# A change to a kernel

A Trainium2 kernel in raw Bass. Each change is traced through the code before it is run; then its result is given, and at the end why.

## The inputs

From the reference program:

~~~python
D_MODEL = 1024
BATCH = 1
SEQ = 128
DEPTH = 4
DEC_BATCH = 1
DEC_SEQ = 256
PAST_LEN = 128
GRID_W = 64
N_MIXERS = 3
N_A = (DEPTH + 2) // 3
N_B = (DEPTH + 1) // 3
N_C = DEPTH // 3
CHUNK = 64
EPS = 1e-6
A_INNER = 2 * D_MODEL
A_HEADS = 4
A_DH = A_INNER // A_HEADS
A_CONV = 3
A_BLK = 4
A_NBLK = A_INNER // A_BLK
B_HEADS = 4
B_DK = D_MODEL // 2
B_DV = D_MODEL
B_DKH = B_DK // B_HEADS
B_DVH = B_DV // B_HEADS
B_RANK = 16
B_TAU = 16.0
C_HEADS = 16
C_DH = D_MODEL // C_HEADS
C_WIN_H = 8
C_WIN_W = 16
kernel_name = 'bidir_mlstm_gla_natten_prefix_step'
F32 = jnp.float32
~~~

The reference program's inputs, by name, type and shape:

~~~text
x_prompt: float32 [1, 128, 1024]
x_sample: float32 [1, 256, 1024]
state_mlstm_C: float32 [1, 2, 2, 4, 512, 512]
state_mlstm_n: float32 [1, 2, 2, 4, 512]
state_mlstm_m: float32 [1, 2, 2, 4]
state_gla_S: float32 [1, 1, 2, 4, 128, 256]
cache_na_k: float32 [1, 1, 16, 128, 64]
cache_na_v: float32 [1, 1, 16, 128, 64]
c: float32 [1, 1024]
c_ctx: float32 [1024]
norm_g: float32 [4, 1024]
w_mod: float32 [4, 1024, 3072]
b_mod: float32 [4, 3072]
a_w_in: float32 [2, 1024, 4096]
a_conv_w: float32 [2, 3, 2048]
a_conv_b: float32 [2, 2048]
a_wq: float32 [2, 512, 4, 4]
a_wk: float32 [2, 512, 4, 4]
a_wv: float32 [2, 512, 4, 4]
a_w_ig: float32 [2, 2, 6144, 4]
a_b_ig: float32 [2, 2, 4]
a_w_fg: float32 [2, 2, 6144, 4]
a_b_fg: float32 [2, 2, 4]
a_out_g: float32 [2, 2048]
a_skip: float32 [2, 2048]
a_w_out: float32 [2, 2048, 1024]
b_w_in: float32 [1, 1024, 3072]
b_w_a1: float32 [1, 2, 1024, 16]
b_w_a2: float32 [1, 2, 16, 512]
b_b_a: float32 [1, 2, 512]
b_out_g: float32 [1, 1024]
b_w_out: float32 [1, 1024, 1024]
c_w_in: float32 [1, 1024, 4096]
c_q_g: float32 [1, 64]
c_k_g: float32 [1, 64]
c_rpb: float32 [1, 16, 15, 31]
c_w_out: float32 [1, 1024, 1024]
~~~

## The kernel

This version passes the check below. Parts that the changes do not touch are left out, as marked.

~~~python
from contextlib import ExitStack
import concourse.bass as bass
from concourse import mybir
from concourse.alu_op_type import AluOpType as ALU
ACT = mybir.ActivationFunctionType
F32 = mybir.dt.float32
I32 = mybir.dt.int32
AX = mybir.AxisListType.X
# ... lines 9 to 15 stand in the diff
NCTX, NLAT = 128, 256
W = NCTX + 1 + NLAT
LAT = NCTX + 1
# ... lines 19 to 23 left out
KINDS = (0, 1, 2, 0)
DEPTH = len(KINDS)
AH, ADH, AI = 4, 512, 2048
AT_ = AI // P
HT = ADH // P
BH, BDK, BDV, RANK = 4, 128, 256, 16
CH, CDH = 16, 64
# ... lines 31 to 41 left out
CHUNK = 4096
COLUMNS_LATE = ((1, 2, 3, 5), (1, 2, 3, 4, 5, 6))
COLUMNS_NOW = ((3, 5), ())
# ... lines 45 to 50 stand in the diff
            out += [(f"modcol{n - 1}", l, 0, 1)] if n in COLUMNS_LATE[l > 0] else []
            out += [(f"modrow{n}", l, 1, 1)] if n < MOD_CHUNKS else []
            out += [(f"modcol{n}", l, 0, 1)] if n in COLUMNS_NOW[l > 0] else []
        return out
    fold = [[("fold", 0, 2)]] + [[(f"fold{x}", 0, 3)] for x in range(4)]
# ... lines 56 to 64 stand in the diff
            phases += [("xm", l, 4, 16)] + (mod(0, 4, 5) if l == 0 else [])
            phases += [("z", l, 4, 16), ("gate", l, 0, 3), ("pre", l, 0, 4), ("cols", l, 0, 1)]
            for h in range(AH):
                first, second = mod(l + 1, 2 * h), mod(l + 1, 2 * h + 1)
                phases += [(f"first{h}", l, 0, 1), (f"ahead{h}", l, 0, 4)] + first
                phases += [(f"c0_{h}", l, 1, 0), (f"state{h}", l, 0, 5)] + second
                phases += [(f"rest{h}", l, 0, 9 if h < AH - 1 else 1)]
            phases += [("turned", l, 0, 4), ("out", l, 4, 8)]
        elif kind == 1:
            phases += [("q", l, 1, 4), ("k", l, 1, 4), ("la", l, 0, 10), ("v", l, 2, 6), ("g", l, 2, 8)]
            phases += [("state", l, 0, 6)] + mod(l + 1, *range(MOD_CHUNKS + 1)) + [("rms", l, 0, 4), ("out", l, 2, 8)]
        else:
            phases += [("q", l, 2, 8), ("k", l, 2, 8), ("rmsq", l, 0, 8), ("v", l, 2, 6), ("rmsk", l, 0, 8),
                       ("g", l, 2, 8), ("turn", l, 0, 2), ("knew", l, 0, 2)]
            for k in range(KD):
                phases += [(f"attn{k}", l, 0, 1)] + mod(l + 1, k)
            phases += [("out", l, 2, 8)]
    phases += [("store", 0, 0, 6)]
    for name, l, chunks, tiles in phases:
# ... lines 84 to 93 left out
def landed():
# ... lines 95 to 99 left out
LANDED = landed()
def trunk(nc, i, o):
    with ExitStack() as ctx:
        def sb(name, cols, dt=F32, rows=P, stack=ctx):
            return stack.enter_context(nc.sbuf_tensor(name, [rows, cols], dt))[:, :]
        def sem(name):
            return ctx.enter_context(nc.semaphore(name))
        acc = [ctx.enter_context(nc.psum_tensor(f"acc{b}", [P, 512], F32))[:, :] for b in range(2)]
        mix = ctx.enter_context(nc.psum_tensor("mix", [P, 6 * 512], F32))[:, :]
# ... lines 109 to 115 left out
        ones, ones_d, ones_h = (t.to_broadcast([P, P]) for t in (ones_1, ones_d1, ones_h1))
        vec = sb("vec", 4 * P)
# ... lines 118 to 122 left out
        rstd = sb("rstd", W)
        eps = sb("eps", 1)
        m0_all = sb("m0_all", 16)
# ... lines 126 to 133 stand in the diff
        def mod_col(part, k, r):
            n = (part * KD + k) * 2 + r
            return modv[:, n:n + 1]
        with ExitStack() as st:
# ... lines 138 to 147 left out
            cst = [sb(f"cst{s}", 2 * ADH, stack=st) for s in range(2)]
# ... lines 149 to 157 left out
            n0q = sb("n0q", AH * HT * 32, stack=st)
# ... lines 159 to 161 left out
            r_ab = sb("r_ab", 2 * TC, rows=64, stack=st)
            r_mf = sb("r_mf", TC, stack=st)
        r_a, r_b = r_ab[:, 0:TC], r_ab[:, TC:2 * TC]
        r_m, r_fl = r_mf[0:64, :], r_mf[64:P, :]
        nst = r_ab[0:2, 0:ADH]
# ... lines 167 to 173 stand in the diff
        wt_rows = z[0:16, 2048:3584]
        gspread = z[:, 3584:3584 + 4 * P]
        wg_cols = z[:, 5120:5120 + 768]
# ... lines 177 to 186 left out
        with ExitStack() as st:
# ... lines 188 to 204 left out
            ga2 = sb("ga2", 2 * BH * BDK, rows=RANK, stack=st)
            gha = sb("gha", 2 * W, rows=RANK, stack=st)
# ... lines 207 to 214 left out
        with ExitStack() as st:
# ... lines 216 to 232 left out
            zrow = sb("zrow", P, rows=112, stack=st)
        cq3, ck3, cv3, cg3 = v3(cq, KD), v3(ck, KD), v3(cv, NT, D), v3(cg, KD)
        cqr3, ckr3 = v3(cqr, KD), v3(ckrt, KD)
        cmix = [mix[:, e * 1024:e * 1024 + 2 * TC + P] for e in range(2)]
# ... lines 237 to 242 stand in the diff
        quad_made = sem("quad_made")
        ring_full = [sem(f"ring_full{s}") for s in range(SLOTS)]
        acc_ready = sem("acc_ready")
# ... lines 246 to 263 left out
        n0_ready = sem("n0_ready")
# ... lines 265 to 304 left out
        def tile(name, l, k=0):
            return TILE0[name, l] + k
        def moved(eng, n):
            eng.wait_ge(acc_moved[n % 2], n // 2 + 1)
        def moved_all(eng, name, l, count):
            for n in (tile(name, l, count - 1), tile(name, l, count - 2)):
                moved(eng, n)
        def done_before(eng, l):
            if l < 0:
                return
            moved_all(eng, "out", l, 8)
            if KINDS[l] == 0:
                n = AH * (A_BEFORE[l] + 1)
                eng.wait_ge(cst_out[0], 32 * n)
                eng.wait_ge(cst_out[1], 32 * n)
                eng.wait_ge(nst_out, 16 * n)
                eng.wait_ge(m_out, 32 * (A_BEFORE[l] + 1))
            elif KINDS[l] == 1:
                eng.wait_ge(gst_out, 16)
            else:
                eng.wait_ge(kv_out, 32)
        A_BEFORE = [sum(k == 0 for k in KINDS[:l]) for l in range(DEPTH)]
# ... lines 327 to 337 left out
        def turntile(l, h, e):
            return headtile(l, h, N_TURN + e) if h < AH - 1 else tile("turned", l, e)
        def rmstile(l, h):
            return tile("rms", l, h)
# ... lines 342 to 355 stand in the diff
                for e in range(2):
                    k = slice(e * dst.shape[1] // 2, (e + 1) * dst.shape[1] // 2)
                    sp.dma_start(dst[:, k], src[:, k]).then_inc(ring_full[slot], 16)
            def chunk(g, dst, src):
                if g >= 2:
                    sp.wait_ge(acc_ready, LAST_USE[g - 2] + 1)
                halves(g % 2, dst, src)
            def stream(name, l, n, w, cols_, k):
# ... lines 364 to 368 left out
                if n > 2:
                    per = LAST_USE[g0 + 1] - LAST_USE[g0]
                    with sp.Fori(0, n // 2 - 1) as it:
                        for s in range(2):
                            sp.wait_ge(acc_ready, it * (2 * per) + (LAST_USE[g0 + s] + 1))
                            halves(s, dst[s], src[:, :, bass.ds(it * (2 * cols_) + (2 + s) * cols_, cols_)])
            def mod_chunk(l, n):
                if l < DEPTH and n < MOD_CHUNKS:
# ... lines 377 to 399 stand in the diff
                        mod_chunk(0, n)
                if kind == 0:
                    j = A_BEFORE[l]
                    stream("xm", l, 4, i["a_w_in"][j, :, 0:AI], 512, KD)
                    if l == 0:
                        for n in range(4, MOD_CHUNKS):
                            mod_chunk(0, n)
                    stream("z", l, 4, i["a_w_in"][j, :, AI:2 * AI], 512, KD)
                    for h in range(AH):
                        mod_chunk(l + 1, 2 * h)
                        g = CHUNK0[f"c0_{h}", l]
                        sp.wait_ge(acc_ready, LAST_USE[g - 2] + 1)
                        for d in range(2):
                            for n in range(G):
                                sp.dma_start(
# ... lines 415 to 417 left out
                        mod_chunk(l + 1, 2 * h + 1)
                    stream("out", l, 4, i["a_w_out"][j], 256, AT_)
                elif kind == 1:
# ... lines 421 to 425 left out
                    for n in range(MOD_CHUNKS):
                        mod_chunk(l + 1, n)
                    stream("out", l, 2, i["b_w_out"][0], 512, KD)
                else:
# ... lines 430 to 432 left out
                    for n in range(MOD_CHUNKS):
                        mod_chunk(l + 1, n)
                    stream("out", l, 2, i["c_w_out"][0], 512, KD)
            for n in range(NT):
                for half in range(2):
                    moved(sp, tile("store", 0, 2 * n + half))
                dst = o["y_prompt"][0] if n == 0 else o["y_sample"][0, (n - 1) * P:n * P]
                sp.dma_start(dst, XIN[n]).then_inc(y_out, 16)
            sp.wait_ge(y_out, 16 * NT)
        @block.tensor
        def _(pe):
# ... lines 444 to 496 left out
            def transposes(n, parts):
                ps = bank(n)
                for out, src in parts:
                    ins = nc.tensor.transpose(out(ps), src, ident[0:src.shape[0], 0:src.shape[0]])
                ins.then_inc(acc_ready, 1)
            pe.wait_ge(const_made, CONSTS)
            pe.wait_ge(const_dve, 1)
# ... lines 504 to 511 stand in the diff
                    (lambda ps, e=e: ps[:, e * P:(e + 1) * P],
                     XIN[n // 2][:, (4 * (n % 2) + e) * P:(4 * (n % 2) + e + 1) * P]) for e in range(4)])
            def mod_columns(l, n):
                moved(pe, tile(f"modrow{n}", l))
# ... lines 516 to 519 left out
            def mod_part(l, n):
                if l == DEPTH:
                    return
                if n in COLUMNS_LATE[l > 0]:
                    mod_columns(l, n - 1)
                if n < MOD_CHUNKS:
                    g = CHUNK0[f"modrow{n}", l]
                    ps = bank(tile(f"modrow{n}", l))
                    pe.wait_ge(ring_full[g % 2], LANDED[g])
                    w3 = ring[g % 2][:, 0:KD * MC].rearrange("p (k n) -> p k n", k=KD)
                    for k in range(KD):
                        q = k % Q
                        ins = mm(ps[q * QR:(q + 1) * QR, 0:MC], sc[:, k * QR:(k + 1) * QR], w3[:, k, :],
                                 k < Q, k >= KD - Q)
# ... lines 534 to 539 stand in the diff
                    pe.wait_ge(sq_ready, KD * l + k + 1)
                    for n, (c0, c1) in enumerate(HALVES):
                        ins = mm(ps[n][:, 0:c1 - c0], ones_d, h3[:, k, c0:c1], k == 0, k == KD - 1)
                        if k == KD - 1:
                            ins.then_inc(acc_ready, 1)
            def fold_start(l):
                ia = A_BEFORE[l]
# ... lines 547 to 554 left out
            def fold(l, x):
                if x == 0:
                    pe.wait_ge(spread_made, A_BEFORE[l] + 1)
                    for t in range(2):
                        moved(pe, tile("fold", l, t))
# ... lines 560 to 562 left out
            def queries_keys(l, h, m):
                H = AH * A_BEFORE[l] + h
# ... lines 565 to 571 left out
                for k in range(HT):
                    r = slice(GR * k, GR * k + GR)
                    for g in range(G):
                        ins = mm(mix[GR * g:GR * g + GR, seg(k * 512, W)], bd4[r, m, g, r], xc3[r, HT * h + g, :],
# ... lines 576 to 590 left out
            def head(l, h):
                ia = A_BEFORE[l]
                H = AH * ia + h
# ... lines 594 to 596 left out
                for n in range(4):
                    r = slice(32 * n, 32 * n + 32)
                    ins = mm(mix[:, seg((2 + n) * 512, TC)],
                             ident[r, 32 * n + h:32 * n + h + 1].to_broadcast([32, P]), r_mf[r, :], True, True)
                ins.then_inc(bcast_ready, 1)
                for n in qkv_tiles(l, h):
                    moved(pe, n)
                if H >= 1:
                    pe.wait_ge(p_ready, 2 * H)
                group(mix[:, 0:P], [(ak3[:, k, 0:P], aq3[:, k, 0:P]) for k in range(HT)])
                for k in range(HT):
                    mm(mix[:, P:P + NLAT], ak3[:, k, seg(TOK[1], P)], aq3[:, k, LAT:W], k == 0, k == HT - 1)
                group(mix[:, 512:512 + NLAT], [(ak3[:, k, seg(TOK[2], P)], aq3[:, k, LAT:W]) for k in range(HT)]
                      ).then_inc(s_ready, 1)
                ps = bank(headtile(l, h, N_QN))
                pe.wait_ge(n0_ready, ia + 1)
                for k in range(HT):
                    ins = mm(ps[32 * k:32 * k + 32, 0:NLAT], n0q[:, seg(32 * (HT * h + k), 32)], aq3[:, k, LAT:W],
# ... lines 615 to 622 left out
                if 2 * h <= MOD_CHUNKS:
                    mod_part(l + 1, 2 * h)
                for d in range(2):
                    pe.wait_ge(p_ready, 2 * H + d + 1)
                    pe.wait_ge(w_ready, 2 * H + d + 1)
                    ps = mix[:, seg((2 + d) * 512, TC)]
                    mm(ps[:, 0:P], ones, pm[d][:, 0:P], True, True)
                    if d == 0:
                        moved(pe, headtile(l, h, N_QN))
                    mm(ps[:, P:TC], ones, pm[d][:, P:TC], True, False)
                    mm(ps[:, P:TC], ones, pm[d][:, TC:640], False, False)
                    mm(ps[:, P:TC], quad[:, d:d + 1].to_broadcast([P, P]), rd[d][:, P:TC], False, True
# ... lines 635 to 638 left out
                if 2 * h + 1 <= MOD_CHUNKS:
                    mod_part(l + 1, 2 * h + 1)
# ... lines 641 to 643 left out
                out = [mix[:, seg((3 + t) * 512, ADH)] for t in range(NT)]
# ... lines 645 to 655 left out
            def head_turn(l, h):
                H = AH * A_BEFORE[l] + h
                pe.wait_ge(num_moved, 2 * H + 2)
                moved(pe, headtile(l, h, N_CTX))
# ... lines 660 to 662 left out
            def mlstm(l):
                ia = A_BEFORE[l]
                linear("xm", l, 4, KD, 4, h3, W, ready=h_ready(l))
                if l == 0:
                    mod_part(0, 4)
                    mod_part(0, 5)
# ... lines 669 to 683 left out
                moved(pe, t)
# ... lines 685 to 697 left out
                for h in range(AH):
                    head(l, h)
                    if h < AH - 1:
# ... lines 701 to 703 left out
                    if h < AH - 1:
                        queries_keys(l, h + 1, 1)
                        context_keys(l, h + 1)
                linear("out", l, 4, AT_, 2, z3, W,
                       ready=lambda kk: pe.wait_ge(u_ready, AH * ia + kk // HT + 1))
            def gla(l):
# ... lines 710 to 715 left out
                for d in range(2):
                    moved(pe, tile("la", l, d))
# ... lines 718 to 736 left out
                for n, level in enumerate(range(LEVELS + 1, -1, -1)):
                    fq, fk = (fqk[level % 2][:, e * BH * TC:(e + 1) * BH * TC] for e in range(2))
                    half = (level % 2) * 3 * 512
# ... lines 740 to 746 left out
                    if level > LEVELS:
                        for m in range(2 * BH):
                            h, back = divmod(m, 2)
                            ins = mm(mix[:, seg(half + m * P, P)], fk[:, seg(h * NLAT + back * P, P)],
                                     fq[:, seg(h * NLAT + (1 - back) * P, P)], True, True)
                    else:
                        for m in range(BH * NT):
                            ins = mm(mix[:, seg(half + m * P, P)], (fk if level else gk)[:, seg(m * P, P)],
                                     fq[:, seg(m * P, P)], True, True)
                    ins.then_inc(att_ready, 1)
                    if 1 <= n <= MOD_CHUNKS + 1:
                        mod_part(l + 1, n - 1)
                pe.wait_ge(att_moved, LEVELS + 2)
                pe.wait_ge(q0_ready, 1)
                for n in range(2 * BH):
# ... lines 762 to 764 left out
                    ps = mix[:, seg((3 + n) % 6 * 512, TC)]
# ... lines 766 to 786 left out
            def natten(l):
# ... lines 788 to 816 left out
                def turn(h):
# ... lines 818 to 820 left out
                    for b in range(7):
                        ins = nc.tensor.transpose(mix[:, seg(4 * 512 + b * P, P)], cp[h % 2][:, b * P:(b + 1) * P],
                                                  ident[:, :])
                    ins.then_inc(ct_ready, 1)
                def values(k):
                    pe.wait_ge(cpt_ready, 2 * k + 2)
                    ps = bank(tile(f"attn{k}", l))
                    for e in range(2):
                        h, r = 2 * k + e, slice(64 * e, 64 * e + 64)
                        mm(ps[r, 0:P], cv3[:, 0, h * CDH:(h + 1) * CDH], cpt[e][:, 0:P], True, True)
                    for b in range(3):
                        for e in range(2):
                            hv, r = slice((2 * k + e) * CDH, (2 * k + e + 1) * CDH), slice(64 * e, 64 * e + 64)
# ... lines 834 to 839 left out
                for k in range(KD):
# ... lines 841 to 843 left out
                    if k:
                        mod_part(l + 1, k - 1)
                    turn(2 * k + 1)
                    values(k)
                mod_part(l + 1, KD - 1)
                linear("out", l, 2, KD, 4, cg3, W, ready=lambda kk: moved(pe, tile(f"attn{kk}", l)))
            moved(pe, tile("vec", 0, 1))
            for l, kind in enumerate(KINDS):
                if l == 0:
                    mod_part(0, 0)
# ... lines 854 to 862 stand in the diff
                        fold(l, h)
                [mlstm, gla, natten][kind](l)
# ... lines 865 to 870 left out
        def _(act):
            steps = [0]
            def link(ins):
                steps[0] += 1
                ins.then_inc(act_step, 1)
                act.wait_ge(act_step, steps[0])
# ... lines 877 to 879 left out
            def move(n, out, src=lambda ps: ps, func=ACT.Copy, **kw_):
                nc.scalar.activation(out, src(ready(n)), func, **kw_).then_inc(acc_moved[n % 2], 1)
            def pair_loop(t0, count, step):
                with act.Fori(0, count // 2) as it:
                    for e in range(2):
# ... lines 885 to 906 stand in the diff
                     lambda ps: ps[:, :].rearrange("p (e t) -> p e t", e=4))
            def fold_start(l):
                for t in range(2):
# ... lines 910 to 912 left out
                    move(tile("fold", l, t), wt4[:, 96 * t:96 * t + 96], lambda ps: ps[:, 384:480])
            def mod_part(l, n):
                if l == DEPTH:
                    return
                def columns(m):
                    move(tile(f"modcol{m}", l), modr[:, seg(8 * m, 8)], lambda ps: ps[:, 0:8])
                if n in COLUMNS_LATE[l > 0]:
                    columns(n - 1)
                if n < MOD_CHUNKS:
                    move(tile(f"modrow{n}", l), mst[:, :], lambda ps: ps[:, 0:MC])
                if n in COLUMNS_NOW[l > 0]:
                    columns(n)
            def norm(l):
                if l:
                    t0 = tile("out", l - 1)
                    with act.Fori(0, KD // 2) as it:
                        for e in range(2):
                            act.wait_ge(acc_moved[(t0 + e) % 2], it + ((t0 + e) // 2 + 1))
                            nc.scalar.activation(hT[:, bass.ds(it * (2 * W) + e * W, W)],
                                                 y[:, bass.ds(it * (2 * W) + e * W, W)], ACT.Square
                                                 ).then_inc(sq_ready, 1)
                else:
                    moved_all(act, "load", 0, 6)
                    for k in range(KD):
# ... lines 937 to 942 stand in the diff
                    nc.scalar.activation(h3[:, k, LAT:W], h3[:, k, LAT:W], ACT.Identity,
                                         scale=mod_col(1, k, 1), bias=mod_col(0, k, 1)).then_inc(h_lat, 1)
            def queries_keys(l, h, m):
                act.wait_ge(qk_ready, 2 * (AH * A_BEFORE[l] + h) + m + 1)
                for e in range(0, HT, 2):
                    src = mix[:, seg(e * 512, 1024)].rearrange("p (e n) -> p e n", e=2)[:, :, 0:W]
                    nc.scalar.activation((ak3 if m else aq3)[:, e:e + 2, :], src, ACT.Copy,
                                         scale=1.0 if m else ADH ** -0.5).then_inc(qk_moved, 1)
            def values(l, h):
                for e in range(NT):
                    move(qkv_tiles(l, h)[e], vtok3[:, e, :])
            def context_keys(l, h):
                move(qkv_tiles(l, h)[NT], ktok[:, :])
            def head(l, h):
                ia = A_BEFORE[l]
                H = AH * ia + h
                act.wait_ge(bcast_ready, H + 1)
                for d in range(2):
                    nc.scalar.activation(wi[d][:, :], mix[:, seg((2 + d) * 512 + P, NLAT)], ACT.Exp, scale=-1.0,
                                         bias=m0_all[:, (ia * 2 + d) * AH + h:(ia * 2 + d) * AH + h + 1])
                    nc.scalar.copy(fl[d][:, :], mix[:, seg((4 + d) * 512, TC)]).then_inc(w_ready, 1)
# ... lines 964 to 967 left out
                for q in range(4):
                    if q == 2 and 2 * h <= MOD_CHUNKS:
                        mod_part(l + 1, 2 * h)
                    if 2 * H + q // 2:
                        act.wait_ge(cst_out[q % 2], 16 * (2 * H + q // 2))
                    for e in range(2):
                        move(headtile(l, h, N_ST + 2 * q + e), cst[q % 2][:, e * ADH:(e + 1) * ADH])
# ... lines 975 to 978 left out
                move(headtile(l, h, N_N), nst[:, :], lambda ps: ps[0:2, :])
                for e in range(HT):
                    v = V_SKIP + ia * AT_ + HT * h + e
                    ins = nc.scalar.mul(xc3[:, HT * h + e, :], xc3[:, HT * h + e, :], vec[:, v:v + 1])
                ins.then_inc(sk_ready, 1)
                if 2 * h + 1 <= MOD_CHUNKS:
                    mod_part(l + 1, 2 * h + 1)
            def head_norm(l, h):
                act.wait_ge(var_ready, AH * A_BEFORE[l] + h + 1)
                nc.scalar.activation(hstd, mvar[:, 1::2], ACT.Sqrt, bias=eps[:, 0:1]).then_inc(std_ready, 1)
            def mlstm(l):
                ia = A_BEFORE[l]
                pair_loop(tile("xm", l), AT_, lambda it, e, ps: nc.scalar.copy(
                    xm[:, bass.ds(it * (2 * (W + 2)) + (e * (W + 2) + 1), W)], ps[:, 0:W]))
                if l == 0:
                    mod_part(0, 4)
                    mod_part(0, 5)
                t0 = tile("z", l)
                with act.Fori(0, AT_ // 2) as it:
                    for e in range(2):
                        act.wait_ge(acc_ready, it * 2 + (t0 + e + 1))
                        nc.scalar.activation(z[:, bass.ds(it * (2 * W) + e * W, W)], acc[(t0 + e) % 2][:, 0:W],
                                             ACT.Silu).then_inc(acc_moved[(t0 + e) % 2], 1)
                        act.wait_ge(conv_step, it * 6 + 3 * (AT_ * ia + e + 1))
                        tmp = xc[:, bass.ds(it * (2 * W) + e * W, W)]
                        nc.scalar.activation(tmp, tmp, ACT.Silu).then_inc(xc_ready, 1)
# ... lines 1005 to 1007 left out
                move(tile("gate", l, 0), grow[:, P:TC], lambda ps: ps[:, LAT:W])
                move(tile("gate", l, 1), r_ig, lambda ps: ps[0:64, 0:TC], ACT.Identity, bias=rowp[:, ia:ia + 1])
                move(tile("gate", l, 2), r_x, lambda ps: ps[0:64, 0:TC], ACT.Identity, bias=rowp[:, 2 + ia:3 + ia])
                moved(act, tile("gate", l, 2))
# ... lines 1012 to 1021 left out
                move(tile("cols", l), cols[:, :], lambda ps: ps[:, 0:256])
                for h in range(AH):
                    head(l, h)
                    head_norm(l, h)
                    if h < AH - 1:
# ... lines 1027 to 1031 left out
            def both_sequences(n, out, **kw_):
                ps = ready(n)
                nc.scalar.activation(out[:, 0:P], ps[:, 0:P], ACT.Identity, **kw_)
                move(n, out[:, P:TC], lambda ps: ps[:, LAT:W], ACT.Identity, **kw_)
            def token_values(l, v3_, first=0, end=6):
                for n in range(first, end):
                    move(tile("v", l, n), v3_[:, n % NT, (n // NT) * 512:(n // NT + 1) * 512])
            def gate_path(l, t):
                pair_loop(tile("g", l), KD, lambda it, e, ps: nc.scalar.activation(
                    t[:, bass.ds(it * (2 * W) + e * W, W)], ps[:, 0:W], ACT.Silu))
            def gla(l):
# ... lines 1043 to 1046 left out
                for d in range(2):
                    move(tile("la", l, d), gha[:, d * W:(d + 1) * W], lambda ps: ps[0:RANK, 0:W])
                for n in range(2 * BH):
                    both_sequences(tile("la", l, 2 + n), dx[0][:, n * TC:(n + 1) * TC], bias=vec[:, V_BA + n:V_BA + n + 1])
# ... lines 1051 to 1059 left out
                def states():
                    for n in range(2):
                        move(tile("state", l, n), kft[:, n * 512:(n + 1) * 512])
                    for n in range(4):
                        move(tile("state", l, 2 + n), gst[:, n * 512:(n + 1) * 512])
                for n, level in enumerate(range(LEVELS + 1, 0, -1)):
                    tc = BH * (NLAT if level > LEVELS else TC)
                    half = 2 ** (level - 1)
                    fq, fk, df, db = (t[level % 2][:, e * BH * TC:e * BH * TC + tc].rearrange(
                        "p (b s t) -> p b s t", s=2, t=half) for t in (fqk, dx) for e in range(2))
# ... lines 1070 to 1080 left out
                    if n >= 2:
                        mod_part(l + 1, n - 2)
                mod_part(l + 1, MOD_CHUNKS)
# ... lines 1084 to 1087 left out
                for n in range(2 * BH):
                    act.wait_ge(o_ready, n + 1)
                    nc.scalar.copy(go3[:, n, :], mix[:, seg((3 + n) % 6 * 512, TC)]).then_inc(o_moved, 1)
# ... lines 1091 to 1098 left out
            def rms(l, h):
                if h:
                    act.wait_ge(ub_ready, h)
                move(rmstile(l, h), rstd[:, 0:TC], lambda ps: ps[:, 0:TC], ACT.Sqrt, bias=eps[:, 0:1])
            def natten(l):
# ... lines 1104 to 1114 left out
                for k in range(KD):
                    move(tile("rmsq", l, k), cqr3[:, k, :], lambda ps: ps[:, 0:W], ACT.Sqrt, bias=eps[:, 0:1])
# ... lines 1117 to 1119 left out
                for k in range(KD):
                    move(tile("rmsk", l, k), ckr3[:, k, :], lambda ps: ps[:, 0:W], ACT.Sqrt, bias=eps[:, 0:1])
                gate_path(l, cg)
                for n in range(2):
                    move(tile("turn", l, n), ckc[:, n * 512:(n + 1) * 512])
                for n in range(2):
                    move(tile("knew", l, n), knt[:, n * 512:(n + 1) * 512])
# ... lines 1127 to 1135 left out
                def turned(h):
                    act.wait_ge(ct_ready, h + 1)
                    nc.scalar.copy(cpt[h % 2], mix[:, seg(4 * 512, 896)]).then_inc(cpt_ready, 1)
                for h in range(CH):
# ... lines 1140 to 1142 left out
                    if h >= 3 and h % 2:
                        mod_part(l + 1, h // 2 - 1)
                turned(CH - 1)
            for l, kind in enumerate(KINDS):
# ... lines 1147 to 1155 stand in the diff
            done_before(act, DEPTH - 1)
            for n in range(2 * NT):
                move(tile("store", 0, n), XIN[n // 2][:, (n % 2) * 512:(n % 2 + 1) * 512])
        @block.vector
        def _(dve):
            steps = [0]
            def link(ins):
                steps[0] += 1
                ins.then_inc(dve_step, 1)
                dve.wait_ge(dve_step, steps[0])
            tt = nc.vector.tensor_tensor
            stt = nc.vector.scalar_tensor_tensor
            for t, x in ((vrow[:, :], 0.0), (rowp[:, :], 0.0), (eps[:, :], EPS), (ones_1, 1.0),
# ... lines 1169 to 1175 left out
            def mod_bias(l, first, end):
                for n in (end // 4 - 2, end // 4 - 1):
                    moved(dve, tile(f"modcol{n}", l))
                return tt(modv[:, 2 * first:2 * end].rearrange("p (c r) -> p c r", r=2),
                          modr[:, 2 * first:2 * end].rearrange("p (c r) -> p c r", r=2),
                          vec[:, V_BMOD + 24 * l + first:V_BMOD + 24 * l + end].unsqueeze(2
                                                                                 ).to_broadcast([P, end - first, 2]), ALU.add)
            def mod_vectors(l):
                if l:
                    dve.wait_ge(h_lat, KD * l)
                    moved_all(dve, "out", l - 1, 8)
                link(mod_bias(l, 0, 3 * KD if l else 2 * KD))
# ... lines 1188 to 1198 stand in the diff
                        tt(h3[:, k, :], y3[:, k, :], inv, ALU.mult).then_inc(hraw_ready, 1)
                    if k:
                        dve.wait_ge(hraw_ready, KD * l + k)
                        nc.vector.tensor_scalar(h3[:, k - 1, 0:P], h3[:, k - 1, 0:P], mod_col(1, k - 1, 0),
                                                mod_col(0, k - 1, 0), ALU.mult, ALU.add).then_inc(h_ctx, 1)
# ... lines 1204 to 1214 left out
            def block_diagonal(l, h):
                w5 = wt4.rearrange("p (m o f) -> p m f o", m=3, o=4)
                for m in range(3):
                    ins = tt(bd4[:, m].rearrange("p e (b o) -> p e b o", o=4),
                             w5[:, m, HT * h:HT * h + HT, :].unsqueeze(2).to_broadcast([P, HT, 32, 4]),
                             mask4.unsqueeze(1).unsqueeze(3).to_broadcast([P, HT, 32, 4]), ALU.mult)
                ins.then_inc(bd_ready, 1)
            def prepare(l):
# ... lines 1223 to 1227 left out
                for x in range(4):
                    ins = nc.vector.tensor_copy(
                        gspread[:, seg(x * P, P)].rearrange("p (b y) -> p b y", y=4),
                        ident.rearrange("p (b y) -> p b y", y=4)[:, :, x:x + 1].to_broadcast([P, P // 4, 4]))
                ins.then_inc(spread_made, 1)
                for q in range(Q):
                    r = slice(q * QR, q * QR + 16)
                    ins = nc.vector.tensor_copy(gsel[r, :].rearrange("p (n c) -> p n c", c=32)[:, :, 0:AH],
                                                ident[r, r].rearrange("p (n c) -> p n c", c=AH))
                ins.then_inc(gsel_ready, 1)
# ... lines 1238 to 1248 stand in the diff
                    out = g_ if x == 0 and m != 1 else rd[n % 2][:, 0:256].rearrange("p (f n) -> p f n", n=16)
                    dve.wait_ge(acc_ready, t + 1)
                    tt(out, acc[t % 2][:, 0:256].rearrange("p (f n) -> p f n", n=16),
                       w5[:, m, :, x].unsqueeze(2).to_broadcast([P, AT_, 16]), ALU.mult).then_inc(acc_moved[t % 2], 1)
                    if x or m == 1:
                        moved(dve, t)
                        ins = tt(g_, g_, out, ALU.add)
# ... lines 1256 to 1261 stand in the diff
                with dve.Fori(0, AT_ // 2) as it:
                    for e in range(2):
                        def x(shift):
                            return xm[:, bass.ds(it * (2 * (W + 2)) + (e * (W + 2) + shift), W)]
                        def w(row):
                            return vec[:, bass.ds(it * 2 + (row + e), 1)]
# ... lines 1268 to 1276 left out
            DIRS = ((0, slice(0, AH)), (1, slice(32, 32 + AH)))
            def gate_rows(l):
                ia = A_BEFORE[l]
# ... lines 1280 to 1282 left out
                nc.vector.memset(r_keep[0:AH, P:P + 1], 0.0)
                nc.vector.memset(r_keep[32:32 + AH, P - 1:P], 0.0)
# ... lines 1285 to 1305 left out
            def head(l, h):
                ia = A_BEFORE[l]
                H = AH * ia + h
                moved(dve, tile("cols", l))
                dve.wait_ge(bcast_ready, H + 1)
                for d, mask in enumerate((mask_f, mask_b)):
                    dve.wait_ge(w_ready, 2 * H + d + 1)
                    m = mix[:, seg((2 + d) * 512, TC)]
# ... lines 1314 to 1324 left out
                for d in range(2):
                    dve.wait_ge(x_ready, 2 * H + d + 1)
                    tt(pm[d][:, 0:TC], pm[d][:, 0:TC], mix[:, 0:TC], ALU.mult)
                    tt(pm[d][:, TC:640], pm[d][:, TC:640], mix[:, 512:512 + NLAT], ALU.mult).then_inc(p_ready, 1)
                for d in range(2):
                    dve.wait_ge(den_ready, 2 * H + d + 1)
                    ins = stt(fl[d][:, :], mix[:, seg((2 + d) * 512, TC)], -1.0, fl[d][:, :], ALU.mult, ALU.max)
                link(ins)
                for d in range(2):
                    ins = tt(rd[d][:, :], mix[:, seg((2 + d) * 512, TC)], fl[d][:, :], ALU.max)
                link(ins)
                for d in range(2):
                    link(nc.vector.reciprocal(rd[d][:, :], rd[d][:, :]))
                    link(tt(wi[d][:, :], wi[d][:, :], rd[d][:, P:TC], ALU.mult))
                    tt(qs3[d], aq3[:, :, LAT:W], wi[d].unsqueeze(1).to_broadcast([P, HT, NLAT]), ALU.mult
                       ).then_inc(qs_ready, 1)
                dve.wait_ge(p_ready, 2 * H + 2)
                for d in range(2):
                    tt(pm[d][:, 0:P], pm[d][:, 0:P], rd[d][:, 0:P], ALU.mult)
                    both = pm[d][:, P:640].rearrange("p (s t) -> p s t", s=2)
                    ins = tt(both, both, rd[d][:, P:TC].unsqueeze(1).to_broadcast([P, 2, NLAT]), ALU.mult)
                link(ins)
                tt(pm[0][:, :], pm[0][:, :], pm[1][:, :], ALU.add).then_inc(a_ready, 1)
                if h < AH - 1:
                    block_diagonal(l, h + 1)
                c = headtile(l, h, N_CTX)
                src = [acc[c % 2], mix[:, seg(4 * 512, ADH)], mix[:, seg(5 * 512, ADH)]]
# ... lines 1352 to 1363 left out
                link(nc.vector.reciprocal(hstd, hstd))
# ... lines 1365 to 1369 left out
                for e in range(HT):
                    v = V_OG + ia * AT_ + HT * h + e
                    t = turntile(l, h, e)
                    dve.wait_ge(acc_ready, t + 1)
                    stt(xc3[:, HT * h + e, :], acc[t % 2][:, 0:W], vec[:, v:v + 1], xc3[:, HT * h + e, :],
                        ALU.mult, ALU.add).then_inc(acc_moved[t % 2], 1)
                for e in (HT - 2, HT - 1):
                    moved(dve, turntile(l, h, e))
                zh = z3[:, HT * h:HT * h + HT, :]
                tt(zh, zh, xc3[:, HT * h:HT * h + HT, :], ALU.mult).then_inc(u_ready, 1)
            def mlstm(l):
# ... lines 1381 to 1385 left out
                for h in range(AH):
                    head(l, h)
            def gla(l):
# ... lines 1389 to 1410 left out
                for d in range(2):
                    end = 0 if d else P - 1
                    ins = tt(kf[:, d * 512:(d + 1) * 512].rearrange("p (h t) -> p h t", h=BH),
                             gb4[:, d, :, end:end + 1].to_broadcast([P, BH, P]), gb4[:, d, :, 0:P], ALU.subtract)
                ins.then_inc(kd_ready, 1)
                def distance(n, level):
# ... lines 1417 to 1419 left out
                    for d in range(2):
# ... lines 1421 to 1427 left out
                        ins = tt(dx[level % 2][:, d * BH * TC:d * BH * TC + tc].rearrange("p (b t) -> p b t", t=size),
                                 src, src[:, :, mid:mid + 1].to_broadcast([P, tc // size, size]), ALU.subtract)
                    ins.then_inc(dist_ready, 1)
                def attention(n, level):
# ... lines 1432 to 1434 left out
                    half = (level % 2) * 3 * 512
                    if level > LEVELS:
                        ins = copy(gax, mix[:, seg(half, 2 * BH * P)])
                    elif level == LEVELS:
                        ins = copy(gat, mix[:, seg(half, BH * TC)])
                    else:
                        ins = nc.vector.copy_predicated(
                            gat.rearrange("p (n t) -> p n t", t=P),
                            gmask[:, level * P:(level + 1) * P].unsqueeze(1).to_broadcast([P, BH * NT, P]),
                            mix[:, seg(half, BH * TC)].rearrange("p (n t) -> p n t", t=P))
# ... lines 1445 to 1469 left out
                for h in range(BH):
                    moved(dve, rmstile(l, h))
                    link(nc.vector.reciprocal(rstd[:, 0:TC], rstd[:, 0:TC]))
                    for e in range(2):
                        n = 2 * h + e
                        ins = stt(go3[:, n, :], go3[:, n, :], vec[:, V_BOG + n:V_BOG + n + 1], rstd[:, 0:TC],
# ... lines 1476 to 1481 left out
            def natten(l):
                done_before(dve, l - 1)
                link(nc.vector.memset(hones, 0.0))
                nc.vector.memset(hones[0:CDH, 0:CDH], 1.0 / CDH)
                link(nc.vector.memset(hones[CDH:P, CDH:P], 1.0 / CDH))
                nc.vector.tensor_scalar(cqg, vec[:, V_QG:V_QG + 1], CDH ** -0.5, None, ALU.mult).then_inc(hones_ready, 1)
                dve.wait_ge(hones_ready, 1)
                for name, x3, r3, gain in (("rmsq", cq3, cqr3, cqg), ("rmsk", ck3, ckr3, vec[:, V_KG:V_KG + 1])):
                    for k in range(KD):
                        moved(dve, tile(name, l, k))
                        link(nc.vector.reciprocal(r3[:, k, :], r3[:, k, :]))
# ... lines 1493 to 1504 left out
                def normalise(h):
                    st_ = cst_[h % 2]
                    dve.wait_ge(cx_ready, h + 1)
                    link(nc.vector.reciprocal(st_[:, 3:6], st_[:, 3:6]))
# ... lines 1509 to 1531 left out
            for l, kind in enumerate(KINDS):
# ... lines 1533 to 1535 left out
                norm(l)
# ... lines 1537 to 1541 left out
        def _(pool):
            steps = [0]
            def link(ins):
                steps[0] += 1
                ins.then_inc(pool_step, 1)
                pool.wait_ge(pool_step, steps[0])
# ... lines 1548 to 1552 left out
            def mlstm(l):
                ia = A_BEFORE[l]
# ... lines 1555 to 1572 left out
                for d in range(2):
                    col = 0 if d else P - 1
                    pool.dma_start(o["new_m"][0, j, d].rearrange("(h x) -> h x", x=1),
                                   r_b[32 * d:32 * d + AH, col:col + 1]).then_inc(m_out, 16)
                moved(pool, tile("cols", l))
                for h in range(AH):
                    moved(pool, qkv_tiles(l, h)[NT])
# ... lines 1580 to 1582 left out
                    for q in range(4):
                        for e in range(2):
                            moved(pool, headtile(l, h, N_ST + 2 * q + e))
                        dst = o["new_C"][0, j, q // 2, h].rearrange("(k p) n -> p k n", p=P)
                        pool.dma_start(dst[:, 2 * (q % 2):2 * (q % 2) + 2, :],
                                       cst[q % 2].rearrange("p (k n) -> p k n", k=2)).then_inc(cst_out[q % 2], 16)
                    moved(pool, headtile(l, h, N_N))
                    pool.dma_start(o["new_n"][0, j, :, h], nst[:, :]).then_inc(nst_out, 16)
            def gla(l):
# ... lines 1592 to 1598 left out
                for n, level in enumerate(range(LEVELS + 1, 0, -1)):
# ... lines 1600 to 1606 left out
                    if n == 2:
                        for m in range(2, 6):
                            moved(pool, tile("state", l, m))
# ... lines 1610 to 1671 left out
~~~

## The check

Each version is built for the chip and then run in the instruction-level simulator with its race detector on. The run must end, and the outputs must be finite and agree with the reference within bounds. A version can fail by a data race, a semaphore race, a deadlock, NaN or inf, wrong values, a read of memory that it has not written, or a refusal by the build. The simulator fills memory that was never written with NaN and refuses most reads of bytes that still belong to an earlier tile.

## Change 1, to the kernel above

~~~diff
--- before.py
+++ after.py
@@ -9,7 +9,8 @@
 P = 128
 D = 1024
 CONSTS = 1
-VECTORS = 30
+VECTORS = 6
+VECTORS_LATE = 24
 LATE = 7
 FOLD_IN = 7
 KD = D // P
@@ -45,6 +46,7 @@
 def plan():
     chunk0, tile0, last_use, c, t = {}, {}, [], 0, 0
     phases = [("vec", 0, 0, 2), ("load", 0, 0, 6)]
+    late = [("late", 0, 0, 2)]
     def mod(l, *parts):
         out = []
         for n in parts if l < DEPTH else ():
@@ -56,9 +58,10 @@
     for l, kind in enumerate(KINDS):
         folds = [[(name, l, *counts) for name, *counts in part] for part in fold]
         if l == 0:
-            phases += mod(0, 0) + folds[0] + folds[1] + mod(0, 1) + folds[2] + mod(0, 2) + folds[3]
-            phases += mod(0, 3) + folds[4]
-        phases += [("norm", l, 0, 2)]
+            phases += mod(0, 0) + folds[0] + folds[1] + mod(0, 1) + folds[2] + late + [("norm", l, 0, 2)]
+            phases += mod(0, 2) + folds[3] + mod(0, 3) + folds[4]
+        else:
+            phases += [("norm", l, 0, 2)]
         if kind == 0:
             if l:
                 phases += sum(folds, [])
@@ -126,8 +129,9 @@
         rowp = sb("rowp", 6, rows=64)
         V_NORM, V_BMOD = 0, 32
         V_CW, V_CB = P, P + 96
-        V_OG, V_SKIP, V_BOG, V_CTX, V_C, V_BA, V_QG, V_KG = (2 * P + x for x in (0, 32, 64, 72, 80, 88, 96, 97))
+        V_OG, V_SKIP, V_BOG, V_BA, V_QG, V_KG = (2 * P + x for x in (0, 32, 64, 88, 96, 97))
         V_N0 = 3 * P
+        V_CTX, V_C = 4 * P, 4 * P + KD
         def v3(t, n, w=W):
             return t[:, 0:n * w].rearrange("p (n w) -> p n w", w=w)
         y3, h3 = v3(y, KD), v3(hT, KD)
@@ -167,7 +171,7 @@
         gfold = kw[0]
         grow = kw[1][:, 0:TC]
         gsel = kw[1][:, TC:TC + P]
-        vrow = cst[0][:, 0:4 * P]
+        vrow = cst[0][:, 0:5 * P]
         r_ig, r_x, r_t = (t[0:64, 0:TC] for t in (pm[0], pm[1], fl[0]))
         r_keep, r_ones, r_ws = (t[0:64, 0:TC] for t in (fl[1], rd[0], rd[1]))
         wg_rows = z[0:48, 0:2048]
@@ -237,6 +241,7 @@
         cb4 = cb.rearrange("p (q h k) -> p q h k", q=2, h=CH)
         rpb_rows = nc.dram_tensor("rpb_rows", (112, P), F32, kind="Internal").ap()
         vec_in, x_in = sem("vec_in"), sem("x_in")
+        vec_late = sem("vec_late")
         late_in = sem("late_in")
         const_made = sem("const_made")
         const_dve = sem("const_dve")
@@ -342,14 +347,14 @@
         def seg(col0, n=None):
             return slice(col0, col0 + n)
         block = ctx.enter_context(nc.Block())
-        def rows(eng, r0, w):
+        def rows(eng, r0, w, landed=vec_in):
             n = 1
             for x in w.shape:
                 n *= x
             b, r = divmod(r0, P)
             flat = w.rearrange(" ".join("abcde"[:len(w.shape)]) + " -> (" + " ".join("abcde"[:len(w.shape)]) + ")")
             eng.dma_start(vrow[r:r + n // P, b * P:(b + 1) * P], flat.rearrange("(r c) -> r c", c=P)
-                          ).then_inc(vec_in, 16)
+                          ).then_inc(landed, 16)
         @block.sync
         def _(sp):
             def halves(slot, dst, src):
@@ -377,23 +382,24 @@
                     g = CHUNK0[f"modrow{n}", l]
                     chunk(g, ring[g % 2][:, 0:KD * MC].rearrange("p (k n) -> p k n", k=KD),
                           i["w_mod"][l].rearrange("(k p) n -> p k n", p=P)[:, :, n * MC:(n + 1) * MC])
-            for n in range(2):
-                mod_chunk(0, n)
+            mod_chunk(0, 0)
             for n in range(NT):
                 src = i["x_prompt"][0] if n == 0 else i["x_sample"][0, (n - 1) * P:n * P]
                 sp.dma_start(XIN[n], src).then_inc(x_in, 16)
+            mod_chunk(0, 1)
             sp.wait_ge(const_dve, 1)
-            rows(sp, V_SKIP, i["a_skip"])
-            rows(sp, V_BOG, i["b_out_g"])
-            rows(sp, V_BA, i["b_b_a"])
+            rows(sp, V_OG, i["a_out_g"], vec_late)
+            rows(sp, V_SKIP, i["a_skip"], vec_late)
+            rows(sp, V_BOG, i["b_out_g"], vec_late)
+            rows(sp, V_BA, i["b_b_a"], vec_late)
             for g in range(G):
                 for k in range(HT):
                     sp.dma_start(vrow[k:64:HT, seg(V_N0 + g * GR, GR)],
                                  i["state_mlstm_n"].rearrange("a j d h (g k p) -> g k (a j d h) p", g=G, k=HT)[g, k]
-                                 ).then_inc(vec_in, 16)
+                                 ).then_inc(vec_late, 16)
             for r0, g in ((V_QG, i["c_q_g"]), (V_KG, i["c_k_g"])):
                 for half in range(2):
-                    sp.dma_start(vrow[r0 - 2 * P:r0 - 2 * P + 1, seg(2 * P + half * CDH, CDH)], g).then_inc(vec_in, 16)
+                    sp.dma_start(vrow[r0 - 2 * P:r0 - 2 * P + 1, seg(2 * P + half * CDH, CDH)], g).then_inc(vec_late, 16)
             for l, kind in enumerate(KINDS):
                 if l == 0:
                     for n in range(2, 4):
@@ -504,8 +510,8 @@
             pe.wait_ge(quad_made, 1)
             pe.wait_ge(vec_in, 16 * VECTORS)
             transposes(tile("vec", 0, 0), [(lambda ps, n=n: ps[:, n * P:(n + 1) * P], vrow[:, n * P:(n + 1) * P])
-                                           for n in range(4)])
-            transposes(tile("vec", 0, 1), [(lambda ps: ps[:, 0:P], vrow[:, 2 * P:3 * P])])
+                                           for n in range(2)])
+            transposes(tile("vec", 0, 1), [(lambda ps: ps[:, 0:2 * KD], vrow[0:2 * KD, 4 * P:5 * P])])
             pe.wait_ge(x_in, 16 * NT)
             for n in range(2 * NT):
                 transposes(tile("load", 0, n), [
@@ -534,6 +540,10 @@
                     ins.then_inc(acc_ready, 1)
                 if n in COLUMNS_NOW[l > 0]:
                     mod_columns(l, n)
+            def late_vectors():
+                pe.wait_ge(vec_late, 16 * VECTORS_LATE)
+                for n in range(2):
+                    transposes(tile("late", 0, n), [(lambda ps: ps[:, 0:P], vrow[:, (2 + n) * P:(3 + n) * P])])
             def norm(l):
                 ps = [bank(tile("norm", l, n)) for n in range(2)]
                 for k in range(KD):
@@ -854,9 +864,13 @@
                     fold_start(0)
                     for h in range(AH):
                         fold(0, h)
+                        if h == 1:
+                            late_vectors()
+                            norm(0)
                         if h < AH - 1:
                             mod_part(0, h + 1)
-                norm(l)
+                else:
+                    norm(l)
                 if kind == 0 and l:
                     fold_start(l)
                     for h in range(AH):
@@ -885,22 +899,21 @@
                         act.wait_ge(acc_ready, it * 2 + (t0 + e + 1))
                         step(it, e, acc[(t0 + e) % 2]).then_inc(acc_moved[(t0 + e) % 2], 1)
             act.wait_ge(const_dve, 1)
+            rows(act, V_CTX, i["c_ctx"])
+            rows(act, V_C, i["c"])
             rows(act, V_NORM, i["norm_g"])
             rows(act, V_BMOD, i["b_mod"])
             rows(act, V_CW, i["a_conv_w"])
             rows(act, V_CB, i["a_conv_b"])
-            rows(act, V_OG, i["a_out_g"])
-            rows(act, V_CTX, i["c_ctx"])
-            rows(act, V_C, i["c"])
             act.dma_start(m0_all[:, :], i["state_mlstm_m"].rearrange("a j d h -> a (j d h)").to_broadcast([P, 16])
                           ).then_inc(late_in, 16)
             for n, w in enumerate((i["a_b_ig"], i["a_b_fg"], i["state_mlstm_m"][0])):
                 for d in range(2):
                     act.dma_start(rowp[32 * d:32 * d + AH, 2 * n:2 * n + 2], w[:, d].rearrange("j h -> h j"),
                                   allow_slow_non_contiguous=True).then_inc(late_in, 16)
-            move(tile("vec", 0, 0), vec[:, :])
+            move(tile("vec", 0, 0), vec[:, 0:2 * P], lambda ps: ps[:, 0:2 * P])
             move(tile("vec", 0, 1), sc.rearrange("p (k r) -> p r k", r=QR)[:, 0:2, :],
-                 lambda ps: ps[:, V_CTX - 2 * P:V_CTX - 2 * P + 16].rearrange("p (r k) -> p r k", r=2), ACT.Silu)
+                 lambda ps: ps[:, 0:2 * KD].rearrange("p (r k) -> p r k", r=2), ACT.Silu)
             for n in range(2 * NT):
                 k0 = 4 * (n % 2)
                 move(tile("load", 0, n), y3[:, k0:k0 + 4, seg(TOK[n // 2], P)],
@@ -937,6 +950,7 @@
                         nc.scalar.activation(h3[:, k, :], y3[:, k, :], ACT.Square).then_inc(sq_ready, 1)
                 for n, (c0, c1) in enumerate(HALVES):
                     move(tile("norm", l, n), rstd[:, c0:c1], lambda ps: ps[:, 0:c1 - c0], ACT.Sqrt, bias=eps[:, 0:1])
+            def norm_scale(l):
                 act.wait_ge(mod_ready, l + 1)
                 for k in range(KD):
                     act.wait_ge(hraw_ready, KD * l + k + 1)
@@ -1147,9 +1161,15 @@
                 if l == 0:
                     mod_part(0, 0)
                     fold_start(0)
-                    for n in range(1, 4):
+                    mod_part(0, 1)
+                    for n in range(2):
+                        move(tile("late", 0, n), vec[:, seg((2 + n) * P, P)], lambda ps: ps[:, 0:P])
+                    norm(0)
+                    for n in range(2, 4):
                         mod_part(0, n)
-                norm(l)
+                else:
+                    norm(l)
+                norm_scale(l)
                 if kind == 0 and l:
                     fold_start(l)
                 [mlstm, gla, natten][kind](l)
@@ -1188,11 +1208,14 @@
                 scale = modv[:, 16:32].rearrange("p (k r) -> p k r", r=2)
                 stt(scale, scale, 1.0, vec[:, V_NORM + 8 * l:V_NORM + 8 * l + 8].unsqueeze(2).to_broadcast([P, KD, 2]),
                     ALU.add, ALU.mult).then_inc(mod_ready, 1)
-            def norm(l):
+            def inverse(l):
                 for n in range(2):
                     moved(dve, tile("norm", l, n))
+                link(nc.vector.reciprocal(mix[:, 0:W], rstd[:, :]))
+            def norm(l):
+                if l:
+                    inverse(l)
                 inv = mix[:, 0:W]
-                link(nc.vector.reciprocal(inv, rstd[:, :]))
                 dve.wait_ge(mod_ready, l + 1)
                 for k in range(KD + 1):
                     if k < KD:
@@ -1238,11 +1261,10 @@
                 dve.wait_ge(mask_ready, A_BEFORE[l] + 1)
                 for t in range(2):
                     moved(dve, tile("fold", l, t))
-                n0 = vec[:, seg(V_N0 + 32 * A_BEFORE[l], 32)].rearrange("p (d n) -> p n d", d=2)
-                nc.vector.tensor_copy(n0q.rearrange("p (n x d) -> p n x d", x=16, d=2),
-                                      n0.unsqueeze(2).to_broadcast([P, AH * HT, 16, 2])).then_inc(n0_ready, 1)
                 w5 = wt4.rearrange("p (m o f) -> p m f o", m=3, o=4)
                 for n in range(12):
+                    if n == 6 and l == 0:
+                        inverse(0)
                     x, m = divmod(n, 3)
                     t = tile(f"fold{x}", l, m)
                     g_ = g4[:, :, m // 2, :]
@@ -1256,6 +1278,12 @@
                         if n < 11:
                             link(ins)
                 ins.then_inc(gfold_ready, 1)
+                if l == 0:
+                    for n in range(2):
+                        moved(dve, tile("late", 0, n))
+                n0 = vec[:, seg(V_N0 + 32 * A_BEFORE[l], 32)].rearrange("p (d n) -> p n d", d=2)
+                nc.vector.tensor_copy(n0q.rearrange("p (n x d) -> p n x d", x=16, d=2),
+                                      n0.unsqueeze(2).to_broadcast([P, AH * HT, 16, 2])).then_inc(n0_ready, 1)
             def conv(l):
                 ia = A_BEFORE[l]
                 t0 = tile("xm", l)
~~~

### Trace

1. The diff, hunk by hunk.
- Constants: `VECTORS` goes 30 to 6; `VECTORS_LATE = 24` is new.
- `plan()`: a `late` phase of 2 tiles. For layer 0, `late` and `norm` move between fold1 and `mod(0, 2)`.
- `V_CTX, V_C` move to block 4 of a row buffer, rows 0 and 8; `vrow` widens to 5P columns of `cst[0]`.
- New semaphore `vec_late`; `rows` takes the semaphore as an argument.
- SP: x loads stand between mod chunks 0 and 1; 24 DMAs signal `vec_late`.
- PE: vec tile 0 has 2 transposes, vec tile 1 has one 16-row transpose; `late_vectors` is new; `norm(0)` follows fold 1.
- ACT: DMA list reordered, `vec` moves changed, `norm` split into `norm` and `norm_scale`, late moves added.
- DVE: `inverse` split from `norm`, called at `n == 6` of the fold; the `n0q` copy goes after `gfold_ready`.

2. Are the two DMA totals right? `vec_in`: ACT issues V_CTX, V_C, V_NORM, V_BMOD, V_CW, V_CB, which is 6. `vec_late`: V_OG, V_SKIP, V_BOG, V_BA give 4, the `G` by `HT` loop gives G*4, and QG/KG give 4. The old total was 30 = 7 (ACT) + 3 + 4G + 4, so G = 4. Late is then 4 + 16 + 4 = 24. Both full counts, 96 and 384, are waited for, and the Trainium skill's DMA page says only the full 16 per DMA means the data landed. The counts agree.

3. Do the widened rows fit and get initialised? `cst{s}` has 2*ADH = 1024 columns and `vrow` takes 640. DVE memsets `vrow[:, :]`, which follows the new width, and both issuing engines wait `const_dve` first. `rows(act, V_CTX, ...)`: divmod(512, 128) = (4, 0), rows 0..7; V_C = 520 gives (4, 8), rows 8..15. No overlap with blocks 0 to 3. Whether another view uses cst[0] columns 512:640 would stand in left-out lines; none is printed. The first printed overwrite of `cst[0]` is ACT's state move in `head`, far behind the late tiles.

4. Is the small transpose right? Input `vrow[0:16, 4P:5P]` is [16, 128], identity `ident[0:16, 0:16]`, output `ps[:, 0:16]`. ACT reads `ps[:, 0:2 * KD]`, exactly the 16 columns written, as (r k) with r=0 ctx and r=1 c. The old read was of columns 72:88 in the same order, so `sc` receives the same values. Vec tile 0 writes and reads only columns 0:256.

5. Tile numbers for layer 0. vec 0,1; load 2..7; modrow0 8; fold 9,10; fold0 11..13; modcol0 14, modrow1 15; fold1 16..18; late 19,20; norm 21,22; modcol1 23, modrow2 24; fold2 25..27; modcol2 28, modrow3 29, modcol3 30; fold3 31..33. PE issues: mod_part 0, fold_start, fold 0, mod_part 1, fold 1, late, norm, mod_part 2, fold 2, mod_part 3, fold 3. This matches number by number. ACT takes 8, 9, 10, 14, 15, 19, 20, 21, 22, 23, 24, 28, 29, 30; DVE takes 11..13, 16..18, 25..27, 31..33. All numbers are covered once. Later tiles shift by 2, so their parity in `acc` is unchanged.

6. Can the engines wait on each other? PE late waits `vec_late`, whose DMAs SP issues with no wait except `const_dve`; chunks 0 and 1 need none. Tiles 19 and 20 reuse accumulators freed by DVE's 17 and 18, which come at n=4,5. ACT then moves 19, 20, squares h3 after the load tiles, and raises `sq_ready`; PE norm waits 1..8 of these. ACT moves 21, 22. DVE at n=6 waits for 21 and 22, that is acc_moved[1] >= 11 and acc_moved[0] >= 12; its earlier tiles are done. PE goes to 23, which needs 21 moved, and 25 needs 23 moved by ACT, which no longer waits for DVE there because `mod_ready` is in `norm_scale`. Had `mod_ready` stayed in `norm`, ACT would have stopped before modcol2; the split removes that cycle. SP chunk 2 waits for modrow0's use, chunk 3 for modrow1's; both precede.

7. Does `mod_bias(0, 0, 16)` still see all four column tiles? It waits for modcol2 (28) and modcol3 (30), both even. modcol1 is 23, odd, so those waits do not name it. PE takes tile 25's accumulator only after 23 moved, and DVE waits acc_ready >= 26 in fold2. The helper `bank` itself is left out, but the acc reuse rule needs this wait, and the order was of the same kind with 19 and 21. Closed through PE.

8. Does the inverse survive from n=6 to the norm multiply? `inverse` writes `mix[:, 0:W]`, 385 fp32 = 1540 bytes, within one 2 KiB bank. The shown fold reads `acc[t % 2]` and writes `g_` or `rd`; mod parts use `acc` tiles. PE's first shown `mix` writes are in queries_keys, whose inputs come after the normalised h. The bodies at 547 to 562 are partly left out; their tiles are consumed from `acc`. `link` makes DVE wait for completion, so the later same-engine reads are ordered, as the Trainium skill's VectorE page requires of a read after a write. `rstd` has no other writer in this stretch.

9. Is h3 safe with its squares made early? ACT writes squares after the loads; PE reads them for 21, 22; DVE overwrites h3 in `norm(0)` after `inverse` saw those moved, hence after PE's last read. `norm_scale` waits `hraw_ready`. For l > 0, DVE calls `inverse(l)` inside `norm`, and ACT calls both parts back to back, so order is preserved.

10. Who writes late `vec` columns before each reader? Tiles 19 and 20 fill 256:384 and 384:512. `n0` reads 384 + 32*ia after `moved` for both when l == 0. ACT's own V_SKIP reads and DVE's V_OG reads come after acc_ready of tile 22 or later, and PE reached 21 and 22 only after 19 and 20 moved. V_BA, V_BOG, V_QG, V_KG are read in layers 1 and 2. `n0_ready` is raised once per mLSTM layer, and PE waits for it in `head` with `ia + 1`. At layer 3 the copy stands after the fold in the same queue, so its overwrite is only later than before.

11. Weighing. No fault has been found. The riskiest new access is the early reciprocal into `mix[:, 0:W]` read much later; `link` and the absence of a printed `mix` writer before the xm phase close it. What remains is the left-out lines: views on cst[0] beyond column 512, and the PE fold bodies. The forecast is that the check passes.

Verdict before the run: it passes the check (chance of passing: 87 in 100).

### Result

The version passed the check. It also gave the right result on a Trainium2 chip.

## Why change 1 passed

A near version failed with a data race:

~~~text
RaceCondition: Single-core race (core 0)
READ(cst0) without proper synchronization with prior op WRITE(cst0) that updates vec_late to 16, but this READ only waited on vec_late >= 0. The prior op is SDMA packets on HWDGE queue of SP (qSPDynamicHW) engines 0,1,2,3,4,5,6,7,8,9,10,11,12,13,14,15 (#7 on engine 0).
Prior Instruction I-60 :  SP DMACopy wait:S[const_dve]>=1 out=[dt.float32@cst0_set+256:[[1024, 32], [1, 128]]] in=[dt.float32@in_a_out_g_set:[[128, 32], [1, 128]]] queue=qSPDynamicHW mode=Copy oob_is_err=True cce_op=AluOpType.bypass single_packet=False ant_dge_precooked=True  update:S[vec_late]+=16
[cut]
~~~

From that version to this one:

~~~diff
--- before.py
+++ after.py
@@ -130,6 +130,7 @@
         V_NORM, V_BMOD = 0, 32
         V_CW, V_CB = P, P + 96
-        V_OG, V_SKIP, V_BOG, V_CTX, V_C, V_BA, V_QG, V_KG = (2 * P + x for x in (0, 32, 64, 72, 80, 88, 96, 97))
+        V_OG, V_SKIP, V_BOG, V_BA, V_QG, V_KG = (2 * P + x for x in (0, 32, 64, 88, 96, 97))
         V_N0 = 3 * P
+        V_CTX, V_C = 4 * P, 4 * P + KD
         def v3(t, n, w=W):
             return t[:, 0:n * w].rearrange("p (n w) -> p n w", w=w)
@@ -171,5 +172,5 @@
         grow = kw[1][:, 0:TC]
         gsel = kw[1][:, TC:TC + P]
-        vrow = cst[0][:, 0:4 * P]
+        vrow = cst[0][:, 0:5 * P]
         r_ig, r_x, r_t = (t[0:64, 0:TC] for t in (pm[0], pm[1], fl[0]))
         r_keep, r_ones, r_ws = (t[0:64, 0:TC] for t in (fl[1], rd[0], rd[1]))
@@ -511,5 +512,5 @@
             transposes(tile("vec", 0, 0), [(lambda ps, n=n: ps[:, n * P:(n + 1) * P], vrow[:, n * P:(n + 1) * P])
                                            for n in range(2)])
-            transposes(tile("vec", 0, 1), [(lambda ps: ps[:, 0:P], vrow[:, 2 * P:3 * P])])
+            transposes(tile("vec", 0, 1), [(lambda ps: ps[:, 0:2 * KD], vrow[0:2 * KD, 4 * P:5 * P])])
             pe.wait_ge(x_in, 16 * NT)
             for n in range(2 * NT):
@@ -913,5 +914,5 @@
             move(tile("vec", 0, 0), vec[:, 0:2 * P], lambda ps: ps[:, 0:2 * P])
             move(tile("vec", 0, 1), sc.rearrange("p (k r) -> p r k", r=QR)[:, 0:2, :],
-                 lambda ps: ps[:, V_CTX - 2 * P:V_CTX - 2 * P + 16].rearrange("p (r k) -> p r k", r=2), ACT.Silu)
+                 lambda ps: ps[:, 0:2 * KD].rearrange("p (r k) -> p r k", r=2), ACT.Silu)
             for n in range(2 * NT):
                 k0 = 4 * (n % 2)
~~~

The place most easily broken is the split of one staging buffer between two semaphores. PE passes `pe.wait_ge(vec_in, 16 * VECTORS)`, which is 96, and transposes at once. Meanwhile SP's 24 DMAs on `vec_late` may still be landing in `vrow`. They write columns 256:512.

`V_CTX, V_C = 4 * P, 4 * P + KD` puts the two early condition vectors in block 4, rows 0..15, and `vrow[0:2 * KD, 4 * P:5 * P]` reads only those rows. Vec tile 0 reads columns 0:256. So every read gated by `vec_in` touches only `vec_in` DMAs and the memset. Blocks 2 and 3 are read in `late_vectors`, after `vec_late` reaches 384.

The near version kept `V_CTX` and `V_C` in block 2 and transposed `vrow[:, 2 * P:3 * P]`. The message names I-60, the `a_out_g` DMA into `cst0` at column 256, 32 rows, and a read that waited on `vec_late >= 0`. The reader is cut off; it is likely that vec tile 1 transpose. The deciding rule, that a read of what an SP DMA writes needs a wait covering the write, comes from the message; the Trainium skill's DMA page adds that only the full count means landed. The near version kept only output columns 72:88, so harm on a chip is unclear (not run).

The trace in hindsight. The forecast was right, but the central risk was closed only in pieces. Step 3 placed the vectors apart ("No overlap with blocks 0 to 3") and step 4 had tile 0 limited to columns 0:256. No step set the `vec_in` reads against the `vec_late` writes. Step 11 named the reciprocal into `mix[:, 0:W]` as riskiest, whereas the near version broke on `cst0`.

The counts 6 and 24, tiles 8..33, the thresholds 11 and 12, and 1540 bytes recount correctly.

Step 7 rests on the left-out `bank`; steps 3, 8 and 11 leave unseen `cst[0]` views and fold bodies open. The simulator pass settles these for the checker; the separate chip run gave right values.

To carry over. When a batch of DMAs into one staging buffer is split over two semaphores, list for each early read the full rectangle it touches, unused rows included, and check that every DMA writing inside it signals the semaphore that the read waits for.
